# A change to a kernel

A Trainium2 kernel in raw Bass. Each change is traced through the code before it is run; then its result is given, and at the end why.

## The inputs

From the reference program:

~~~python
D_MODEL = 1024
BATCH = 1
SEQ = 256
DEPTH = 1
MEM_LEN = 256
MLA_NOPE = 128
MLA_ROPE = 64
MLA_V = 128
MLA_HEADS = D_MODEL // MLA_V
MLA_KV_RANK = 256
GLA_HEADS = 4
GLA_DK = D_MODEL // 2 // GLA_HEADS
GLA_DV = D_MODEL // GLA_HEADS
GLA_GATE_RANK = 16
GLA_GATE_NORMALIZER = 16.0
GLA_CHUNK = 64
MEM_HEADS = 4
MEM_DQK = 64
MEM_DV = D_MODEL // MEM_HEADS
N_BRANCHES = 3
D_FF = 4 * D_MODEL
ATTN_BLOCK = 128
ROPE_THETA = 10000.0
EPS = 1e-6
IN_SPLITS = (
    MLA_HEADS * (MLA_NOPE + MLA_ROPE),
    MLA_KV_RANK,
    MLA_ROPE,
    GLA_HEADS * GLA_DK,
    GLA_HEADS * GLA_DK,
    GLA_HEADS * GLA_DV,
    GLA_GATE_RANK,
    GLA_HEADS * GLA_DV,
    MEM_HEADS * MEM_DQK,
    N_BRANCHES * D_MODEL,
)
D_IN = sum(IN_SPLITS)
SSM_WIDTH = D_MODEL
SSM_GROUP = 16
SSM_GROUPS = SSM_WIDTH // SSM_GROUP
SSM_STATE = 64
SSM_CHUNK = 128
DT_MIN = 1e-3
DT_MAX = 1e-1
HEAD_DIM = 64
HEADS_PER_GROUP = D_MODEL // 128
DILATED_GROUPS = ((128, 1), (512, 4), (2048, 16))
def setup_inputs(seed=0):
    out = dict(first_inputs(seed))
    for name, value in second_inputs(seed + 1).items():
        if name != "x":
            out[name + "_2"] = value
    return out
def setup_inputs(seed=0):
    import zlib
    import numpy as np
    out = dict(_drawn_inputs(seed))
    spreads = {}
    factors = {'g_mix': 4.056,
     'b_gate': 8.0,
     'g_ckv': 8.0,
     'g_q_nope': 8.0,
     'g_k_nope': 8.0,
     'g_q_rope': 8.0,
     'g_k_rope': 8.0,
     'b_gla_gate': 8.0,
     'g_gla_out': 8.0,
     'g_mem': 8.0,
     'g_q_mem': 8.0,
     'g_k_mem': 8.0,
     'g_ffn': 3.342,
     'norm_w_2': 8.0,
     'lam_re_2': 64.0,
     'lam_im_2': 64.0,
     'log_dt_2': 64.0,
     'b_re_2': 64.0,
     'b_im_2': 64.0,
     'c_re_2': 64.0,
     'c_im_2': 64.0,
     'q_norm_w_2': 8.0,
     'k_norm_w_2': 8.0}
    for name, (base, spread) in spreads.items():
        noise = np.random.default_rng([zlib.crc32(name.encode()), seed]).standard_normal(out[name].shape)
        drawn = base * np.exp(spread * noise) if base else spread * noise
        out[name] = __import__('jax').numpy.asarray(drawn.astype(out[name].dtype))
    for name, factor in factors.items():
        out[name] = (out[name] * factor).astype(out[name].dtype)
    return out
~~~

## The kernel

This version passes the check below. Parts that the changes do not touch are left out, as marked.

~~~python
from contextlib import ExitStack
import concourse.bass as bass
from concourse import mybir
import numpy as np
F32 = mybir.dt.float32
I32 = mybir.dt.int32
ACT = mybir.ActivationFunctionType
ALU = mybir.AluOpType
AX = mybir.AxisListType
P = 128
SEQ = 256
TT = SEQ // P
DM = 1024
KD = DM // P
EPS = 1e-6
MH, NOPE, ROPE, DV = 8, 128, 64, 128
QW = NOPE + ROPE
RANK = 256
GH, GK, GV, GR = 4, 128, 256, 16
EH, EQ, EV = 4, 64, 256
FF = 4 * DM
C_Q = 0
C_CKV = MH * QW
C_GQ = C_CKV + RANK + ROPE
C_GK = C_GQ + GH * GK
C_GV = C_GK + GH * GK
C_GA = C_GV + GH * GV
C_GR = C_GA + GR
# ... lines 29 to 32 left out
CH = 128
NDIL, DH, DD = 3, 8, 64
# ... lines 35 to 37 left out
C_ZS = DM
C_DQ = 2 * DM
C_DK = C_DQ + NDIL * DW
C_DVV = C_DK + NDIL * DW
# ... lines 42 to 47 stand in the diff
TWO_PI_A = 6.28125
TWO_PI_B = 0.0019350051879882812
TWO_PI_C = 3.019916e-07
PI_IN = 3.1415925
ROOT_BITS = float(0x5f3759df)
COLS = {}
for _name, _n in (("g_mix", 8), ("g_mem", 8), ("g_ffn", 8), ("norm_w_2", 8), ("g_ckv", 2), ("g_q_nope", 1),
                  ("g_k_nope", 1), ("b_gla_gate", 4), ("d_skip_2", 8)):
    COLS[_name] = (sum(n for _, n in COLS.values()), _n)
NCOLS = sum(n for _, n in COLS.values())
# ... lines 58 to 64 stand in the diff
T_DQK = T_B + 4 + 12
T_M = T_DQK + 24 + 4
SCORES = 37
RG, MV, GT, UP = 3, 4, 5, 6
DK = UP + 4
RS = DK + 1
RA, GLU, SO, WP = RS + 1, RS + 2, RS + 3, RS + 4
NG = WP + 1
# ... lines 73 to 82 stand in the diff
    out += halves(GT, C_GATE)
    j = [(f"gate{i}", "w_in", C_GATE + 512 * i, 512) for i in (4, 5, 2, 3)]
    j += [(f"wo{i}", "w_o", 512 * i, 512) for i in range(2)]
    out += [(n, n, w, 0, DM, c, m) for n, w, c, m in j]
    for i in range(4):
        out += halves(UP + i, DM * i, "w_up")
# ... lines 89 to 92 left out
    j += [("za", "w_in_2", C_ZA, DW)]
# ... lines 94 to 96 left out
    out += halves(DK, C_DK + DW, "w_in_2")
    out += halves(RS, C_RS, "w_in_2") + halves(RA, C_RA, "w_in_2") + halves(GLU, 0, "w_glu_2")
    out += [(f"ao{i}", f"ao{i}", "w_attn_out_2", 0, DW, 512 * i, 512) for i in range(2)]
    return out + halves(SO, 0, "w_ssm_out_2") + halves(WP, 0, "w_o_2")
JOBS = jobs_table()
JOB = {job[0]: n for n, job in enumerate(JOBS)}
OUTS = list(dict.fromkeys(job[1] for job in JOBS if job[1] != "down"))
# ... lines 104 to 108 left out
LAST_JOB = {job[1]: job[0] for job in JOBS}
FIRST_JOB = {job[1]: job[0] for job in reversed(JOBS)}
BY_TOKENS = (("gate2", "gate3"), ("wo0", "wo1"), ("us0", "us1"))
HALVES = []
for _job in JOBS:
    _pair = next((x for x in BY_TOKENS if _job[0] in x), None)
    if _job[1][:-1] in GROUPS:
        continue
    if _job[1] == "down":
        HALVES.append((_job[0], 1))
    elif _pair is None:
        HALVES += [(_job[0], 0), (_job[0], 1)]
    elif _job[0] == _pair[0]:
# ... lines 122 to 135 stand in the diff
    "score_ready": "TensorE: banks of scores, values or states", "score_taken": "those banks out of PSUM",
    "act_step": "ScalarE's own", "dve_step": "VectorE's own", "pool_step": "GpSimd's own",
    "group_product": "TensorE: products of the groups of seven, in order", "group_act": "ScalarE: Q1 and Q5 copied, first block out",
    "group_rows": "sums of a group's rows", "group_sums": "sums of a group's weights: T1, T3, T2, T4",
    "second_out": "blocks made of sums alone", "group_z": "Q5 less Q7 out of PSUM", "first_out": "Q6 and the second block out of PSUM", "last_out": "the third block out of PSUM",
    "one_ready": "the column of ones", "x_ss": "squares of a tile of x", "mem_ss": "squares of a tile of the memory",
    "x_rows": "normalised tiles of x", "mem_rows": "normalised tiles of the memory", "ckv_rows": "tiles of the latent",
    "kpe_rows": "rotated key, twice", "key_zero": "GpSimd: zeros beside the rotated key, then beside the memory's keys", "q_rows": "queries without rotation", "qpe_rows": "rotated queries",
    "k_rows": "keys without rotation", "m_rows": "memory attention's queries, then keys",
    "dqk_rows": "one group's queries or keys of the dilated attention",
    "dk_squared": "ScalarE: squares of the last two groups' keys, third group first",
# ... lines 147 to 149 left out
    "gate_ln": "ScalarE: ln(1 + exp(-|x|)) of the forget gates", "silu_sig": "ScalarE: sigmoids of a tile's output gates",
    "silu_done": "a tile's output gates times their sigmoids", "level_diff": "exponents of a level",
    "level_exp": "ScalarE: decays of a level", "level_ready": "decayed queries and keys of a level",
    "amat": "lanes of the products within a tile",
    "gate_in": "a tile of one of the last two gates, biased", "gate_sig": "ScalarE: sigmoids of a gate, or of its tile",
    "y_rows": "a tile's half of the gated sum", "residual": "a tile's half of x with a branch's output added",
    "ff_ready": "ScalarE: blocks of squared rows of the feed-forward", "rows_mixed": "a group's sums of squared rows",
# ... lines 157 to 163 stand in the diff
    "u2_late": "ScalarE: their second half",
    "h_ready": "halves of two tiles of states", "ssm_ready": "TensorE: tiles of state space outputs",
    "ssm_taken": "those tiles out of PSUM", "z_silu": "gates times their sigmoids",
    "gelu_z": "argument of the gelu's sigmoid", "gelu_sig": "ScalarE: that sigmoid", "gelu_ready": "halves of the gelu",
    "gates_ready": "ScalarE: sigmoids of both gates, attention's first", "glu_sig": "ScalarE: sigmoids of the glu's blocks",
    "yss": "blocks of the gated state space output",
    "m_sum": "a tile's half of the gated sum", "last_right": "right half of Q7 of the last group out of PSUM", "result": "a tile's half of the result",
}
def done(name, half):
    return HALVES.index((name, half)) + 1
def taken(name):
    own = {"wo0": ("residual", 3), "wo1": ("residual", 4),
           "gate2": ("gate_in", 3), "gate3": ("gate_in", 4)}
    for i, g in enumerate(GROUPS):
        own[g + "a"], own[g + "b"] = ("first_out", i + 1), ("last_out", i + 1)
    if name in own:
        return own[name]
    by_dve = name in BY_DVE
    return ("taken_dve" if by_dve else "taken_act",
            sum(o not in own and (o in BY_DVE) == by_dve for o in OUTS[:OUTS.index(name) + 1]))
def act_at(i, n):
    return 3 * i + n - max(i - SO, 0) - (i > GT)
def product_at(i, q):
    return 7 * i + ORDERS[i].index(q) + 1
def squared_blocks(g):
    return 4 * (g // 2) + (3 if g % 2 else 4)
def build(nc, d, out):
    with ExitStack() as ctx:
        def sb(name, shape, dt=F32):
            return ctx.enter_context(nc.sbuf_tensor(name, shape, dt))
        sems = {name: ctx.enter_context(nc.semaphore(name)) for name in SEMAPHORES}
        def sem(name):
            return sems[name]
        ident = sb("ident", [P, P])
        masks = sb("masks", [P, 1 + NDIL, SEQ])
        pcol = sb("pcol", [P, NCOLS])
        prow = sb("prow", [NCOLS, P])
        inv = sb("inv", [P, 40])
        ring = sb("ring", [P, RING, KD * 512])
        hT = sb("hT", [P, KD, SEQ])
        xres = sb("xres", [P, TT, DM])
        st = sb("stats", [P, 400])
        gains = sb("gains", [P, sum(w for _, w in GAINS)])
# ... lines 207 to 213 stand in the diff
        for name, w in GAINS:
            gain[name] = gains[:, at:at + w]
            at += w
# ... lines 217 to 240 left out
        ckv = a1(640)
# ... lines 242 to 252 left out
        aT = a1(256)
# ... lines 254 to 263 left out
        cs = a2(ST * 2 * CH)
        hup = a2(8192)
        m0 = a2(256)
        lane = a2(12 * ST)
        cc = a2(4096)
        bt = a2(4096); c_turned = bt[:, 0:2048]
        work_at = a2.at
        xn2 = a2(2048)
        bexp = a2(4096)
        a2(2048)
# ... lines 274 to 279 stand in the diff
        assert mixed.at <= a2.at
        mixed_rows = arena[:, mixed.at - 2048:mixed.at]
        powers = [[a2(ST) for _ in range(2)] for _ in range(7)]
        tmp_cs = hT[:, :, :].rearrange("p k n -> p (k n)")
        a3 = Place(ST * 2 * CH)
        uT = a3(2048)
        zs = a3(2048); xn3 = zs
        za = a3(1024)
        vd = a3(3072)
        assert a3.at <= ST * 2 * CH + 8192
# ... lines 290 to 292 left out
        hst = arena[:, work_at:work_at + 8 * 512]
# ... lines 294 to 301 left out
        assert a4.at <= ST * 2 * CH
# ... lines 303 to 314 left out
        pair = [ctx.enter_context(nc.psum_tensor(f"pair{i}", [P, 1024], F32)) for i in range(2)]
        bank = {k: [ctx.enter_context(nc.psum_tensor(f"{k}{i}", [P, 512], F32)) for i in range(2)]
                for k in ("turned", "score")}
        m0_bank = bank["score"][0]
        first, second = (pair[OUTS.index(f"g{UP + 3}{x}") % 2] for x in "ab")
        product = {1: bank["turned"][0][:, :], 2: first[:, 0:512], 3: first[:, 512:1024], 4: bank["score"][1][:, :], 5: second[:, 0:512],
                   6: second[:, 512:1024], 7: bank["score"][0][:, :]}
        def quarters(g):
            r = hup[:, 1024 * g:1024 * g + 1024].rearrange("p (k t) -> p k t", t=SEQ)
            slot = STREAMED.index(JOB[f"down{g}"]) % RING
            w = ring[:, slot, :].rearrange("p (k n) -> p k n", n=DM)
            rows = [r[:, 0:2, 0:P], r[:, 2:4, 0:P], r[:, 0:2, P:SEQ], r[:, 2:4, P:SEQ]]
            weights = [w[:, 0:2, 0:512], w[:, 0:2, 512:DM], w[:, 2:4, 0:512], w[:, 2:4, 512:DM]]
# ... lines 328 to 330 left out
        def group(i):
# ... lines 332 to 335 left out
            if i < DK:
# ... lines 337 to 339 left out
                rows = sum_rows[i] if i < UP else up_rows
            else:
                t2, t3 = tail_t2[i].rearrange("p (k n) -> p k n", n=512), b12
                rows = tail_rows[i]
# ... lines 344 to 355 left out
        def by_tokens(x):
            x3 = x.rearrange("p (t c) -> p t c", c=DM)
            return [x3[:, t, 512 * n:512 * n + 512] for t in range(TT) for n in range(2)]
        def by_channels(x):
            x3 = x.rearrange("p (c t) -> p c t", t=SEQ)
            return [x3[:, 4 * n:4 * n + 4, P * t:P * t + P] for t in range(TT) for n in range(2)]
# ... lines 362 to 364 left out
        def stacks(i):
            u4 = uT.rearrange("p (m c s) -> p m c s", c=CH, s=2)
            v4 = u2.rearrange("p (m h c) -> p m h c", h=2, c=CH)
# ... lines 368 to 376 left out
        def _(sp):
            def rows_of(names):
                for name in names:
                    a, n = COLS[name]
                    sp.dma_start(prow[a:a + n, :], d[name].rearrange("o (a b) -> (o a) b", b=P)).then_inc(sem("rows_in"), 16)
            def constants_of_rows():
                sp.dma_start(inv[:, :], d["c_inv"]).then_inc(sem("consts_in"), 16)
                for i, name in enumerate(("positions", "positions_2")):
                    for t in range(TT):
                        sp.dma_start(posi[:, TT * i + t:TT * i + t + 1],
                                     d[name][:, P * t:P * t + P].rearrange("o (p a) -> (o p) a", a=1)).then_inc(sem("consts_in"), 16)
                sp.dma_start(wgate[0:GR, :], d["w_gla_gate"][0]).then_inc(sem("consts_in"), 16)
                for name, w in GAINS:
                    src = d[name].rearrange("o a b -> o (a b)") if len(d[name].shape) == 3 else d[name]
                    sp.dma_start(gain[name], src.to_broadcast([P, w])).then_inc(sem("consts_in"), 16)
            sp.dma_start(xres[:, 0, :], d["x"][0, 0:P, :]).then_inc(sem("x_in0"), 16)
            sp.dma_start(xres[:, 1, :], d["x"][0, P:2 * P, :]).then_inc(sem("x_in1"), 16)
            rows_of(list(COLS)[4:])
            for n, j in enumerate(STREAMED):
                name, _, w, r0, rows, c0, cols = JOBS[j]
                slot = n % RING
                if n == 1:
                    sp.wait_ge(sem("x_in1"), 16)
                if n == RING:
                    constants_of_rows()
                if n == 2:
# ... lines 403 to 414 stand in the diff
                sp.wait_ge(sem("result"), n + 1)
                sp.dma_start(out[0, P * t:P * t + P, c:c + w], xres[:, t, c:c + w]).then_inc(sem("stored"), 16)
            sp.wait_ge(sem("stored"), 80)
        @block.gpsimd
        def _(pool):
# ... lines 420 to 426 left out
            pool.wait_ge(sem("weights2"), 16)
            pool.dma_start(masks[:, :, :], d["c_masks"]).then_inc(sem("masks_in"), 16)
            pool.dma_start(levels.rearrange("p (l n) -> p l n", n=32), d["c_levels"]).then_inc(sem("masks_in"), 16)
            for n, i in enumerate(GATES):
# ... lines 431 to 436 left out
                elif n >= 4:
                    pool.wait_ge(sem("taken_dve"), taken(f"gate{GATES[n - 2]}")[1])
# ... lines 439 to 447 left out
                    pool.dma_start(cnat[:, 1024 * i:1024 * i + 1024].rearrange("p (j h n) -> p j h n", h=2, n=SN)[:, :, half, :],
                                   d[name][0].rearrange("(j g) c n -> (g c) j n", g=8)).then_inc(sem("ssm_in"), 16)
            pool.dma_start(srow[0:ST, 0:128], d["lam_re_2"][0].rearrange("(j a) n -> j (a n)", a=2)).then_inc(sem("ssm_in"), 16)
# ... lines 451 to 456 stand in the diff
            for i in range(2):
                for a in range(2):
                    pool.tensor_copy(bx[64 * a:64 * a + 64, i, :, 1, SP_ * a:SP_ * a + SP_],
# ... lines 460 to 462 left out
        def _(act):
# ... lines 464 to 468 left out
            def arrived(name, half=1):
                act.wait_ge(sem("half_done"), done(LAST_JOB[name], half))
                return pair[OUTS.index(name) % 2]
            def take(name, dst, func=ACT.Copy, scale=1.0, cols=512):
                for t in range(TT):
                    p = arrived(name, 1 if name in SPLIT_TOKENS else t)
                    ins = act.activation(dst(t), p[:, 512 * t:512 * t + cols], func, scale=scale)
                ins.then_inc(sem("taken_act"), 1)
            def turned(dst, n, scale=None, rows=P):
                i = n_turn[0]
                n_turn[0] += 1
                act.wait_ge(sem("turned_ready"), i + 1)
                src = bank["turned"][i % 2][0:rows, 0:n]
                if scale is None:
                    act.activation(dst, src, ACT.Copy).then_inc(sem("turned_taken"), 1)
                else:
                    w = n // len(scale)
                    for k, s in enumerate(scale):
                        ins = act.activation(dst[:, w * k:w * k + w], src[:, w * k:w * k + w], ACT.Copy, scale=s)
                    ins.then_inc(sem("turned_taken"), 1)
# ... lines 489 to 492 left out
            def row_norm(t, src, lo, name, sink):
                act.activation(sink, src, ACT.Square, accum_out=st[:, 280 + lo // 2 + t:281 + lo // 2 + t]).then_inc(sem(name + "_ss"), 1)
                squared[name] = squared.get(name, 0) + 1
                act.wait_ge(sem(name + "_ss"), squared[name])
            def turned_keys(halves, n):
# ... lines 498 to 500 left out
                for e, dst in enumerate(halves):
                    r = slice(64 * e, 64 * e + 64)
                    ins = act.activation(dst[r, :], bank["turned"][i % 2][r, 0:n], ACT.Copy)
                ins.then_inc(sem("turned_taken"), 1)
            def turned_rows(t, dst, gain_name=None, blocks=(0, 1)):
                for g in blocks:
# ... lines 507 to 509 left out
                    src = bank["turned"][i % 2][:, :].rearrange("p (k n) -> p k n", n=P)
                    if gain_name is None:
                        ins = act.activation(dst[:, 4 * g:4 * g + 4, P * t:P * t + P], src, ACT.Copy)
                    else:
                        for k in range(4):
                            ins = act.activation(dst[:, 4 * g + k, P * t:P * t + P], src[:, k, :], ACT.Copy,
# ... lines 516 to 518 left out
            def group_copy(i, q):
                act.wait_ge(sem("group_product"), product_at(i, q))
                if i:
                    act.wait_ge(sem("second_out"), i)
                if i >= DK and q == 1:
                    act.wait_ge(sem("last_out"), i)
                act.activation(temporaries(i)[q == 5], group(i)[0][1 if q == 1 else 3], ACT.Copy).then_inc(sem("group_act"), 1)
            def group_first(i, dst, scale=1.0):
                act.wait_ge(sem("group_product"), product_at(i, 2))
                src = group(i)[0][1]
                if len(dst.shape) == 3:
                    src = src.rearrange("p (c t) -> p c t", t=P)
                act.activation(dst, src, ACT.Relu if UP <= i < DK else ACT.Copy, scale=scale).then_inc(sem("group_act"), 1)
            def square_first(i):
                group_first(i, quarter_of_hidden(i, 0))
# ... lines 534 to 546 left out
            turned(pcol[:, :], NCOLS)
            act.wait_ge(sem("turned_taken"), 1)
            for t in range(TT):
                turned_rows(t, hT, "g_mix")
            act.wait_ge(sem("mem_in"), 16)
# ... lines 552 to 558 stand in the diff
            qg3, kg3 = (x.rearrange("p (c s) -> p c s", s=SEQ) for x in (qgT, kgT))
            group_first(0, qg3[:, :, 0:P], GK ** -0.5)
            turned_rows(1, memT3, "g_mem")
            act.wait_ge(sem("angle"), 1)
            link(act.activation(rope[:, 1, :, :], rope[:, 1, :, :], ACT.Sin))
# ... lines 564 to 577 stand in the diff
            act.activation(dec, dec, ACT.Ln, bias=1.0).then_inc(sem("gate_ln"), 1)
            take("q2", lambda t: q3[:, t, 1024:1536])
            k3 = kv_tok.rearrange("p (t c) -> p t c", c=MH * (NOPE + DV))
            k_squared = knT.rearrange("p (t h c) -> p t h c", t=TT, c=NOPE)
            for i in range(4):
                for t in range(TT):
                    p = arrived(f"kv{i}", t)
                    act.activation(k3[:, t, 512 * i:512 * i + 512], p[:, 512 * t:512 * t + 512], ACT.Copy)
                    keys = p[:, 512 * t:512 * t + 512].rearrange("p (h c) -> p h c", c=NOPE + DV)[:, :, 0:NOPE]
                    ins = act.activation(k_squared[:, t, 2 * i:2 * i + 2, :], keys, ACT.Square)
                ins.then_inc(sem("taken_act"), 1)
            for g in range(2):
                turned(qnT[:, 512 * g:512 * g + 512], 512, [col("g_q_nope")])
            vg3 = vg.rearrange("p (t c) -> p t c", c=DM)
            group_copy(2, 1)
            for g in range(2, 4):
                turned(qnT[:, 512 * g:512 * g + 512], 512, [col("g_q_nope")])
            group_copy(2, 5)
            for g in range(2):
                turned(qpT[:, 512 * g:512 * g + 512], 512)
            group_first(2, vg3[:, 0, 0:512])
            for g in range(4):
                turned(knT[:, 512 * g:512 * g + 512], 512, [col("g_k_nope")])
# ... lines 601 to 612 left out
            for h in range(MH + 2):
                if h == 1:
                    group_copy(RG, 1)
                    group_copy(RG, 5)
                if h == 2:
                    group_first(RG, by_tokens(r_gla)[0])
                if h == 7:
                    take("mq", lambda t: mq3[:, t, :], cols=256)
                if h == 9:
                    take("mk", lambda t: mk3[:, t, :], cols=256)
                    group_copy(MV, 1)
                    group_copy(MV, 5)
                if 1 <= h <= MH:
                    turned(softT[:, 512 * ((h - 1) % 2):512 * ((h - 1) % 2) + 384], 384)
# ... lines 627 to 637 left out
            def gate_sigmoid(n, half=None):
# ... lines 639 to 642 left out
                else:
                    act.wait_ge(sem("taken_dve"), taken(f"gate{GATES[n]}")[1])
# ... lines 645 to 705 left out
            for i in range(2):
# ... lines 707 to 711 left out
                ins.then_inc(sem("taken_act"), 1)
            act.wait_ge(sem("taken_act"), taken("us1")[1])
# ... lines 714 to 719 left out
            for i in range(2):
# ... lines 721 to 727 left out
                ins.then_inc(sem("taken_act"), 1)
# ... lines 729 to 734 left out
            ins.then_inc(sem("taken_act"), 1)
# ... lines 736 to 740 left out
            for n, name in enumerate(("dq0", "dq1", "dq2", "dk0")):
# ... lines 742 to 747 left out
                ins.then_inc(sem("taken_act"), 1)
# ... lines 749 to 802 left out
        def _(dve):
# ... lines 804 to 808 left out
            def step(ins):
                count[0] += 1
                ins.then_inc(sem("dve_step"), 1)
            def mark(ins, name):
                own[name] = own.get(name, 0) + 1
                ins.then_inc(sem(name), 1)
                dve.wait_ge(sem(name), own[name])
            def arrived(name, half=1):
                dve.wait_ge(sem("half_done"), done(LAST_JOB[name], half))
                return pair[OUTS.index(name) % 2]
# ... lines 819 to 858 left out
            def weights_in(name):
                n = STREAMED.index(JOB[name])
                dve.wait_ge(sem(f"weights{n % RING}"), 16 * (n // RING + 1))
# ... lines 862 to 954 left out
            dve.wait_ge(sem("taken_act"), taken("ckv")[1])
            ck = ckv.rearrange("p (t c) -> p t c", c=RANK + ROPE)
# ... lines 957 to 987 left out
            def q_squares(h0, h1):
                for t in range(TT):
                    qt = q_tok[:, MH * QW * t + QW * h0:MH * QW * t + QW * h1]
                    sq = junk[:, 0:QW * (h1 - h0)]
                    if h1 == MH:
                        dve.wait_ge(sem("taken_act"), taken("q2")[1])
# ... lines 994 to 1031 left out
            dve.wait_ge(sem("taken_act"), taken("kv3")[1])
# ... lines 1033 to 1069 left out
            def m_squares(i):
                dve.wait_ge(sem("taken_act"), taken(("mq", "mk")[i])[1])
# ... lines 1072 to 1299 left out
            dve.wait_ge(sem("turned_taken"), T_LANE)
# ... lines 1301 to 1319 left out
            def c_times_f(i):
                if i == 0:
                    dve.wait_ge(sem("turned_taken"), T_C)
                    dve.wait_ge(sem("c_zero"), 1)
# ... lines 1324 to 1336 left out
            def c_times_step():
                ta, tb = (mixed_rows[:, 1024 * i:1024 * i + 1024].rearrange("p (j c) -> p j c", c=32) for i in range(2))
                for i in range(2):
                    step(tt(ta, cv[:, 1, 0], (ar, ai)[i], ALU.mult))
# ... lines 1341 to 1351 left out
            def mix(g):
# ... lines 1353 to 1356 left out
                step(tt(s3, a21, a11, ALU.subtract))
# ... lines 1358 to 1360 left out
                n = STREAMED.index(JOB[f"down{g}"])
                dve.wait_ge(sem(f"weights{n % RING}"), 16 * (n // RING + 1))
# ... lines 1363 to 1373 left out
            for i in range(UP, UP + 4):
# ... lines 1375 to 1377 left out
                if i == UP:
                    c_times_f(0)
                if i == UP + 1:
# ... lines 1381 to 1387 stand in the diff
                group_z(i)
                group_t4(i)
                group_middle(i, *hidden(i))
# ... lines 1391 to 1398 left out
            c4 = cs.rearrange("p (j r t) -> p j r t", r=2, t=CH)
            every, low, high = slice(0, ST), slice(0, ST // 2), slice(ST // 2, ST)
# ... lines 1401 to 1403 left out
            def turns_real(n, js):
                w = js.stop - js.start
                a, b = ((hst if js is high else tmp_cs)[:, 1024 * i:1024 * i + w * n].rearrange("p (j t) -> p j t", t=n) for i in range(2))
                er, ei = (bc(x[:, js].unsqueeze(2), [P, w, n]) for x in powers[n.bit_length() - 1])
                step(tt(a, c4[:, js, 0, 0:n], er, ALU.mult))
                link(tt(b, c4[:, js, 1, 0:n], ei, ALU.mult))
                link(tt(c4[:, js, 0, n:2 * n], a, b, ALU.subtract))
            def turns_imag(n, js):
                w = js.stop - js.start
                a, b = ((hst if js is high else tmp_cs)[:, 1024 * i:1024 * i + w * n].rearrange("p (j t) -> p j t", t=n) for i in range(2))
                er, ei = (bc(x[:, js].unsqueeze(2), [P, w, n]) for x in powers[n.bit_length() - 1])
                step(tt(a, c4[:, js, 0, 0:n], ei, ALU.mult))
# ... lines 1416 to 1461 left out
            def z_silu(z):
                dve.wait_ge(sem("taken_act"), taken(z)[1])
                x = za if z == "za" else zs[:, 1024 * int(z[2]):1024 * int(z[2]) + 1024]
                mark(tt(x, x, raw, ALU.mult), "z_silu")
            def dqk_squares(n, squares, at):
                if n < 4:
                    dve.wait_ge(sem("taken_act"), taken(("dq0", "dq1", "dq2", "dk0")[n])[1])
# ... lines 1469 to 1492 left out
            dve.wait_ge(sem("taken_act"), taken("us0")[1])
# ... lines 1494 to 1633 left out
            def gated(dst, src, r, name=None):
# ... lines 1635 to 1657 left out
            gated(w, h[4], rs4[2], "last_out")
# ... lines 1659 to 1677 left out
            for n, p in enumerate((h[4], h[1])):
                dve.wait_ge(sem("group_product"), product_at(WP, 4) + n)
                right = slice(256 * n, 256 * n + 256)
                mark(tt(x4[2][:, right], p[:, right], x4[2][:, right], ALU.add), "result")
        @block.tensor
        def _(pe):
            n_unit = {"turned": 0, "score": 0}
# ... lines 1685 to 1691 left out
            def turn(name, blocks):
                b = unit("turned")
                a = 0
                for x in blocks:
                    rows = x.shape[0]
                    ins = pe.transpose(b[0:x.shape[1], a:a + rows], x, ident[0:rows, 0:rows])
                    a += rows
                ins.then_inc(sem("turned_ready"), 1)
                turned_at[name] = n_unit["turned"]
            def is_turned(name):
                pe.wait_ge(sem("turned_taken"), turned_at[name])
            def matmuls(name, half):
# ... lines 1704 to 1714 stand in the diff
                    act_ = lambda k: memT[:, SEQ * k:SEQ * k + SEQ]
                elif o.startswith("ao"):
                    act_ = lambda k: yaT[:, SEQ * k:SEQ * k + SEQ]
                else:
                    act_ = lambda k: hT[:, k, :]
                if o in SPLIT_TOKENS:
                    return [(p[:, SEQ * c + P * half:SEQ * c + P * half + P], ws[:, k, P * c:P * c + P],
                             act_(k)[:, P * half:P * half + P], k == 0, k == nk - 1) for c in range(4) for k in range(nk)]
                if cols < P:
                    return [(p[0:cols, 0:SEQ], ws[:, k, :], act_(k), k == 0, k == nk - 1)
                            for k in range(nk // 2 * half, nk // 2 * (half + 1))]
                if o in CHANNEL_MAJOR:
                    return [(p[:, SEQ * c:SEQ * c + SEQ], ws[:, k, P * c:P * c + P], act_(k), k == 0, k == nk - 1)
                            for c in (2 * half, 2 * half + 1) for k in range(nk)]
                return [(p[:, 512 * half:512 * half + cols], act_(k)[:, P * half:P * half + P], ws[:, k, :], k == 0, k == nk - 1) for k in range(nk)]
            finished = [0]
            def half_job(name, half, sub=0, of=1):
                j = JOB[name]
                o = JOBS[j][1]
                if half == 0 and sub == 0:
                    if JOBS[j][2]:
                        n = STREAMED.index(j)
                        pe.wait_ge(sem(f"weights{n % RING}"), 16 * (n // RING + 1))
                    i = OUTS.index(o)
                    if i >= 2 and FIRST_JOB[o] == name:
                        by, v = taken(OUTS[i - 2])
# ... lines 1741 to 1743 left out
                lo, hi = n * sub // of, n * (sub + 1) // of
                for o_, s, m, a, b in mm[lo:hi]:
                    ins = pe.matmul(o_, s, m, start=a, stop=b)
                if sub == of - 1:
# ... lines 1748 to 1752 left out
            def job(name):
                half_job(name, 0)
                half_job(name, 1)
# ... lines 1756 to 1759 left out
            def turn_rows(name, x, t, blocks=(0, 1)):
                for g in blocks:
                    turn(name, [x[:, DM * t + P * k:DM * t + P * k + P] for k in range(4 * g, 4 * g + 4)])
# ... lines 1763 to 1765 left out
            def group_multiply(i, q, channels=False, sub=0, of=1):
                h, (a11, a12, a21, a22), (b11, b12, b21, b22), (s1, s2, s3, s4), (t2, t3) = group(i)
                a, b = OUTS.index(f"g{i}a"), OUTS.index(f"g{i}b")
                def came(name):
                    n = STREAMED.index(JOB[name])
                    pe.wait_ge(sem(f"weights{n % RING}"), 16 * (n // RING + 1))
# ... lines 1772 to 1775 left out
                def free(out):
                    by, v = taken(out)
                    pe.wait_ge(sem(by), v)
                bank_, rows, weights = {1: (1, a11, b11), 5: (3, s1, t2), 2: (1, a12, b21), 7: (4, s3, t3), 3: (3, s4, b22),
# ... lines 1780 to 1806 left out
                if channels:
                    for c in range(4 * sub // of, 4 * (sub + 1) // of):
                        for k in range(4):
                            ins = pe.matmul(h[bank_][:, P * c:P * c + P], weights[:, k, P * c:P * c + P], rows[:, k, :],
                                            start=not onto and c == 0 and k == 0, stop=k == 3, skip_group_check=True)
                else:
                    for k in range(4 * sub // of, 4 * (sub + 1) // of):
                        ins = pe.matmul(h[bank_], rows[:, k, :], weights[:, k, :], start=not onto and k == 0, stop=k == 3,
                                        skip_group_check=True)
                if sub == of - 1:
# ... lines 1817 to 1821 left out
            turn("cols", [prow[:, :]])
            for _n in range(3):
                pe.matmul(bank["score"][0][:, 0:P], ident[:, :], ident[:, :], start=True, stop=True)
            pe.wait_ge(sem("x_rows"), 1)
# ... lines 1826 to 1831 stand in the diff
            is_turned("x first")
            half_job("ckv", 0, 1, 2)
            is_turned("x")
            half_job("ckv", 1)
            group_multiply(0, 1, True)
            group_multiply(0, 5, True)
            pe.wait_ge(sem("mem_rows"), 1)
            turn_rows("mem", mem_tok, 0)
            group_multiply(0, 2, True)
            pe.wait_ge(sem("mem_rows"), 2)
# ... lines 1842 to 1858 stand in the diff
            is_turned("ckv")
            for i in range(4):
                job(f"kv{i}")
            q16 = q_tok.rearrange("p (t h c) -> p t h c", t=TT, c=QW)
            k16 = kv_tok.rearrange("p (t h c) -> p t h c", t=TT, c=NOPE + DV)
            def turn_heads(name, x, g):
                turn(name, [x[:, t, h, 0:NOPE] for h in (2 * g, 2 * g + 1) for t in range(TT)])
# ... lines 1866 to 1868 left out
            group_multiply(2, 1)
            for g in range(2, 4):
                turn_heads("qn", q16, g)
            group_multiply(2, 5)
            pe.wait_ge(sem("qpe_rows"), 1)
            for g in range(2):
                turn("qp", ktiles(qpe, MH * ROPE)[4 * g:4 * g + 4])
            group_multiply(2, 2)
# ... lines 1877 to 1879 left out
            group_multiply(2, 7)
            for g in range(2, 4):
                turn_heads("kn", k16, g)
            for q in (3, 6):
                group_multiply(2, q)
            is_turned("kn")
            pe.wait_ge(sem("key_zero"), 2)
            for h in range(MH + 2):
                if h == 0:
                    group_multiply(2, 4)
                elif h < 5:
                    for q in ((1, 5), (2, 7), (3, 6), (4,))[h - 1]:
                        group_multiply(RG, q)
                elif h < 9:
                    fill(["mq", "mk"], h - 5, 2)
                else:
                    group_multiply(MV, 1)
                    group_multiply(MV, 5)
# ... lines 1898 to 2026 left out
            pe.wait_ge(sem("ab_ready"), 2)
# ... lines 2028 to 2047 left out
            def multiply(q, g):
                (a11, a12, _, a22), (b11, b12, b21, b22), (s1, s2, s3, s4), (t2, t3, t4) = quarters(g)
                rows, weights = {1: (a11, b11), 2: (a12, b21), 3: (s4, b22), 4: (a22, t4), 5: (s1, b12), 6: (s2, t2), 7: (s3, t3)}[q]
# ... lines 2051 to 2058 left out
            pe.wait_ge(sem("turned_taken"), n_unit["turned"])
            pe.wait_ge(sem("m0_taken"), 1)
            for g in range(6):
                n = STREAMED.index(JOB[f"down{g}"])
                pe.wait_ge(sem("ff_ready"), squared_blocks(g))
                pe.wait_ge(sem(f"weights{n % RING}"), 16 * (n // RING + 1))
                multiply(1, g)
                if g == 0:
                    by, v = taken(f"g{UP + 3}a")
# ... lines 2068 to 2075 left out
                if g == 0:
                    by, v = taken(f"g{UP + 3}b")
# ... lines 2078 to 2081 left out
            n = STREAMED.index(JOB["down6"])
            pe.wait_ge(sem(f"weights{n % RING}"), 16 * (n // RING + 1))
# ... lines 2084 to 2091 left out
            n = STREAMED.index(JOB["down7"])
            pe.wait_ge(sem(f"weights{n % RING}"), 16 * (n // RING + 1))
# ... lines 2094 to 2103 left out
            is_turned("x")
            half_job("us0", 0)
            pe.wait_ge(sem("x_rows"), 6)
            turn_rows("x", xn3, 1)
            half_job("us1", 0)
            is_turned("x")
            half_job("us0", 1)
            half_job("us1", 1)
            def states(m):
                b = bank["turned"][m % 2]
                pe.wait_ge(sem("h_ready"), 4 * m + 4)
                if m >= 2:
# ... lines 2116 to 2131 stand in the diff
            def drive(m):
                two = [unit("score") for _ in range(2)]
                for h in range(2):
                    for i in range(2):
                        for k, b in enumerate(two):
                            r = slice(64 * k, 64 * k + 64)
                            n = 2 * m + h
                            ins = pe.matmul(b[:, 256 * h + P * i:256 * h + P * i + P], bt[r, 2048 * i + P * n:2048 * i + P * n + P],
                                            u2[r, CH * n:CH * n + CH], start=True, stop=True)
                            if h and i:
                                ins.then_inc(sem("score_ready"), 1)
            early = ["dv0", "dv1", "dv2", "zs0", "zs1", "za", "dq0", "dq1"]
            pe.wait_ge(sem("turned_taken"), n_unit["turned"])
            pe.wait_ge(sem("m0_taken"), 1)
# ... lines 2146 to 2162 left out
            def turn_dqk(n):
                pe.wait_ge(sem("dqk_rows"), n + 1)
                for k in range(2):
                    turn(f"dqk{n}", ktiles(raws[n % 2][0], DW)[4 * k:4 * k + 4])
            pe.wait_ge(sem("ssm_taken"), 8)
            for n, name in enumerate(("dq2", "dk0")):
                turn_dqk(n)
                job(name)
            turn_dqk(2)
            for q in (1, 5, 2):
                group_multiply(DK, q)
            turn_dqk(3)
            for q in (7, 3, 6, 4):
                group_multiply(DK, q)
            for q in (1, 5, 2, 7):
                group_multiply(RS, q)
# ... lines 2179 to 2271 left out
def constants():
    p, k = np.arange(P)[:, None], np.arange(SEQ)[None, :]
    back = P + p - k
    masks = [np.where(back >= 0, 0.0, NEG)]
# ... lines 2276 to 2307 left out
~~~

## The check

Each version is built for the chip and then run in the instruction-level simulator with its race detector on. The run must end, and the outputs must be finite and agree with the reference within bounds. A version can fail by a data race, a semaphore race, a deadlock, NaN or inf, wrong values, a read of memory that it has not written, or a refusal by the build. The simulator fills memory that was never written with NaN and refuses most reads of bytes that still belong to an earlier tile.

## Change 1, to the kernel above

~~~diff
--- before.py
+++ after.py
@@ -42,6 +42,7 @@
 C_ZA = C_DVV + NDIL * DW
 C_RS = C_ZA + DW
 C_RA = C_RS + DM
+FIRST = RANK + ROPE + GR
 RING = 3
 NEG = -1e30
 ROUND = 12582912.0
@@ -58,7 +59,7 @@
 GAINS = (("g_q_rope", 64), ("g_k_rope", 64), ("g_q_mem", 64), ("g_k_mem", 64), ("g_gla_out", 256),
          ("q_norm_w_2", 192), ("k_norm_w_2", 192))
 LEVELS = (64, 32, 16, 8, 4, 2, 1)
-T_LANE = 40
+T_LANE = 41
 T_C = T_LANE + 6
 T_X = T_C + 2
 T_B = T_X + 8
@@ -73,10 +74,9 @@
 def jobs_table():
     def halves(g, c0, w="w_in"):
         return [(f"g{g}{'xy'[i]}", f"g{g}{'ab'[i]}", w, 512 * i, 512, c0, DM) for i in range(2)]
-    out = [("ckv", "ckv", "w_in", 0, DM, C_CKV, RANK + ROPE)] + halves(0, C_GQ)
-    out += [("ga", "ga", "w_in", 0, DM, C_GA, GR)] + halves(1, C_Q)
+    out = [("ckv", "ckv", "w_in", 0, DM, C_CKV, FIRST)] + halves(0, C_GQ) + halves(1, C_Q)
     out += [("gg", "gg", None, 0, DM, 0, 0), ("q2", "q2", "w_in", 0, DM, C_Q + 1024, 512)]
-    out += [(f"kv{i}", f"kv{i}", "w_ukv", 0, RANK, 512 * i, 512) for i in range(4)]
+    out += [(f"kv{i}", f"kv{i}", None if i else "w_ukv", 0, RANK, 512 * i, 512 if i else 2048) for i in range(4)]
     out += halves(2, C_GV)
     out += halves(RG, C_GR)
     out += [("mq", "mq", "w_in", 0, DM, C_MQ, 256), ("mk", "mk", "w_mem_kv", 0, DM, 0, 256)] + halves(MV, 256, "w_mem_kv")
@@ -122,14 +122,14 @@
         HALVES += [(_n, _t) for _t in range(2) for _n in _pair]
 BY_DVE = {"gg", "wo0", "wo1", "ao0", "ao1"} | {f"gate{i}" for i in range(2, 6)}
 SPLIT_TOKENS = ("us0", "us1")
-CHANNEL_MAJOR = {"ga", "us0", "us1", "zs0", "zs1", "za"}
+CHANNEL_MAJOR = {"us0", "us1", "zs0", "zs1", "za"}
 STREAMED = [n for n, job in enumerate(JOBS) if job[2]]
 GATES = (0, 1, 4, 5, 2, 3)
 SEMAPHORES = {
     "x_in0": "first tile of x", "x_in1": "second tile of x", "mem_in": "the memory", "ident_in": "the identity",
     "rows_in": "parameters that become columns", "consts_in": "gains, positions and the gate's weight", "masks_in": "masks and levels",
     "bgate0": "bias of the even gates", "bgate1": "bias of the odd gates", "ssm_in": "state space parameters",
-    "weights0": "weights in slot 0", "weights1": "weights in slot 1", "weights2": "weights in slot 2",
+    "weights0": "weights in slot 0", "weights1": "weights in slot 1", "weights2": "weights in slot 2", "ga_in": "the forget gate's first weights, behind the latent's",
     "stored": "tiles of the result in DRAM",
     "half_done": "TensorE: halves of jobs", "taken_act": "ScalarE: outputs out of PSUM", "taken_dve": "outputs out of PSUM",
     "turned_ready": "TensorE: groups of transposes", "turned_taken": "ScalarE: groups of transposes out of PSUM",
@@ -157,7 +157,7 @@
     "weights_mixed": "a group's sums of weights, in two parts", "product": "TensorE: products of the last groups",
     "bexp_ready": "GpSimd: B spread over its group's channels", "dt_ready": "ScalarE: exp(log dt)",
     "theta": "angle and log of the modulus", "trig": "ScalarE: cosine, sine and modulus", "lane_rows": "lane parameters",
-    "ab_ready": "halves of the step times B", "mixer_out": "gated linear attention's output, normalised", "c_zero": "GpSimd: C zeroed",
+    "ab_ready": "halves of the step times B", "mixer_out": "gated linear attention's output, normalised", "c_zero": "GpSimd: C zeroed, then the places of B times C",
     "c_ready": "quarters of C times f", "ca_ready": "halves of that times the step",
     "m0_ready": "TensorE: B times C, by group", "m0_taken": "that product out of PSUM",
     "u_ready": "state space inputs, even and odd steps stacked", "u2_ready": "first half of those stacks",
@@ -207,7 +207,7 @@
         rope = sb("rope", [P, 2, TT, 40])
         posi = sb("posi", [P, 2 * TT], I32)
         posf = sb("posf", [P, 2 * TT])
-        carry = sb("carry", [P, 4])
+        a_tok = sb("a_tok", [P, TT * GR])
         AR = 33860
         arena = sb("arena", [P, AR])
         gain, at = {}, 0
@@ -274,6 +274,8 @@
         cnat, bnat, srow, tmp_c = arena[:, 4096:6144], arena[:, 13312:14336], arena[:, 6144:7680], arena[:, 2048:4096]
         up_t3, up_t2, up_rows = cs[:, 0:2048], cs[:, 2048:4096], cs[:, 4096:6144]
         up_q1, up_q5, up_z, up_v = (cs[:, 6144 + 512 * i:6656 + 512 * i] for i in range(4))
+        m0_at = [gains[:, P * m:P * m + P] for m in range(4)] + [masks[:, 0, P * m:P * m + P] for m in range(2)] \
+            + [m0[:, P * m:P * m + P] for m in range(2)]
         mixed = Place(work_at)
         wmix = [[mixed(1024) for _ in range(3)] for _ in range(2)]
         rmix = [[mixed(256) for _ in range(4)] for _ in range(2)]
@@ -403,12 +405,16 @@
                     sp.dma_start(mem_tok.rearrange("p (t c) -> p t c", c=DM),
                                  d["mem"][0].rearrange("(t p) c -> p t c", p=P)).then_inc(sem("mem_in"), 16)
                 if n >= RING:
-                    before = JOBS[STREAMED[n - RING]][0]
+                    before = JOBS[STREAMED[n - RING]][0].replace("kv0", "kv3")
                     if before[:-1] in GROUPS:
                         sp.wait_ge(sem("group_product"), product_at(GROUPS.index(before[:-1]), 7 if before[-1] == "x" else 4))
                     else:
                         sp.wait_ge(sem("half_done"), done(before, 1))
                 dst = ring[:, slot, 0:rows // P * cols].rearrange("p (k n) -> p k n", n=cols)
+                if name == "ckv":
+                    sp.dma_start(dst[:, :, 0:RANK + ROPE], d[w][0, :, c0:c0 + RANK + ROPE].rearrange("(k p) n -> p k n", p=P)).then_inc(sem(f"weights{slot}"), 16)
+                    sp.dma_start(dst[:, :, RANK + ROPE:FIRST], d[w][0, :, C_GA:C_GA + GR].rearrange("(k p) n -> p k n", p=P)).then_inc(sem("ga_in"), 16)
+                    continue
                 src = d[w][0, r0:r0 + rows, c0:c0 + cols].rearrange("(k p) n -> p k n", p=P)
                 sp.dma_start(dst, src).then_inc(sem(f"weights{slot}"), 16)
             for n, (t, c, w) in enumerate(((0, 0, 512), (0, 512, 512), (1, 512, 512), (1, 0, 256), (1, 256, 256))):
@@ -451,6 +457,8 @@
             pool.dma_start(srow[0:ST, 128:256], d["lam_im_2"][0].rearrange("(j a) n -> j (a n)", a=2)).then_inc(sem("ssm_in"), 16)
             pool.dma_start(srow[0:ST, 256:258], d["log_dt_2"][0:1, :].rearrange("o (j a) -> (o j) a", a=2)).then_inc(sem("ssm_in"), 16)
             pool.memset(cc, 0.0).then_inc(sem("c_zero"), 1)
+            for x in (gains[:, 0:512], masks[:, 0, :], m0):
+                pool.memset(x, 0.0).then_inc(sem("c_zero"), 1)
             pool.wait_ge(sem("mixer_out"), 1)
             link(pool.memset(bexp, 0.0))
             pool.wait_ge(sem("ssm_in"), 16 * 9)
@@ -552,7 +560,11 @@
             for t in range(TT):
                 row_norm(t, mem_tok[:, DM * t:DM * t + DM], 4, "mem", junk)
             ck = ckv.rearrange("p (t c) -> p t c", c=RANK + ROPE)
-            take("ckv", lambda t: ck[:, t, :], cols=RANK + ROPE)
+            for t in range(TT):
+                p = arrived("ckv", t)
+                act.activation(ck[:, t, :], p[:, 512 * t:512 * t + RANK + ROPE], ACT.Copy)
+                ins = act.activation(a_tok[:, GR * t:GR * t + GR], p[:, 512 * t + RANK + ROPE:512 * t + FIRST], ACT.Copy)
+            ins.then_inc(sem("taken_act"), 1)
             group_copy(0, 1)
             turned_rows(0, memT3, "g_mem")
             group_copy(0, 5)
@@ -564,14 +576,13 @@
             act.activation(rope[:, 0, :, :], rope[:, 0, :, :], ACT.Sin).then_inc(sem("rope_ready"), 1)
             act.wait_ge(sem("last_out"), 1)
             act.activation(qg3[:, :, P:SEQ], qg3[:, :, P:SEQ], ACT.Copy, scale=GK ** -0.5)
-            p = arrived("ga")
-            act.activation(aT[0:GR, :], p[0:GR, 0:SEQ], ACT.Copy).then_inc(sem("taken_act"), 1)
             q3 = q_tok.rearrange("p (t c) -> p t c", c=MH * QW)
             group_copy(1, 1)
+            turned(aT[0:GR, :], SEQ, rows=GR)
+            group_copy(1, 5)
+            group_first(1, q3[:, 0, 0:512])
             turned(ckvT, 512, [col("g_ckv", 0), col("g_ckv", 1)])
             turned_keys((kpeT[:, 0:SEQ], kpeT[:, SEQ:2 * SEQ]), SEQ)
-            group_copy(1, 5)
-            group_first(1, q3[:, 0, 0:512])
             act.wait_ge(sem("taken_dve"), taken("gg")[1])
             link(act.activation(dec, bT, ACT.Abs))
             link(act.activation(dec, dec, ACT.Exp, scale=-1.0))
@@ -1381,7 +1392,14 @@
                     c_times_step()
                 if i == UP + 2:
                     dve.wait_ge(sem("m0_ready"), 1)
-                    mark(dve.tensor_copy(m0, m0_bank[:, 0:256]), "m0_taken")
+                    dve.wait_ge(sem("c_zero"), 4)
+                    for k in range(4):
+                        q = slice(32 * k, 32 * k + 32)
+                        for lo, x in ((0, gains[q, 0:512]), (128, masks[q, 0, :]), (192, m0[q, :])):
+                            x3 = x.rearrange("p (m c) -> p m c", c=P)
+                            n = 32 * x3.shape[1]
+                            ins = dve.tensor_copy(x3[:, :, q], m0_bank[q, lo:lo + n].rearrange("p (m c) -> p m c", c=32))
+                            step(ins) if (k, lo) != (3, 192) else mark(ins, "m0_taken")
                 if i == UP + 3:
                     dve.wait_ge(sem("turned_taken"), T_B)
                     mix(0)
@@ -1704,11 +1722,15 @@
                 j = JOB[name]
                 _, o, w, r0, rows, c0, cols = JOBS[j]
                 p = pair[OUTS.index(o) % 2]
-                if w is None:
+                if o == "gg":
                     return [(p[:, SEQ * h:SEQ * h + SEQ], wgate[0:GR, P * h:P * h + P], aT[0:GR, :], True, True)
                             for h in (2 * half, 2 * half + 1)]
                 nk = rows // P
-                ws = ring[:, STREAMED.index(j) % RING, 0:nk * cols].rearrange("p (k n) -> p k n", n=cols)
+                if o.startswith("kv"):
+                    ws = ring[:, STREAMED.index(JOB["kv0"]) % RING, :].rearrange("p (k n) -> p k n", n=2048)[:, :, c0:c0 + 512]
+                    cols = 512
+                else:
+                    ws = ring[:, STREAMED.index(j) % RING, 0:nk * cols].rearrange("p (k n) -> p k n", n=cols)
                 if o.startswith("kv"):
                     act_ = lambda k: ckvT[:, SEQ * k:SEQ * k + SEQ]
                 elif o == "mk":
@@ -1826,6 +1848,7 @@
             turn_rows("x low", xn1, 0, (0,))
             turn_rows("x first", xn1, 0, (1,))
             is_turned("x low")
+            pe.wait_ge(sem("ga_in"), 16)
             half_job("ckv", 0, 0, 2)
             pe.wait_ge(sem("x_rows"), 2)
             turn_rows("x", xn1, 1)
@@ -1842,17 +1865,20 @@
             turn_rows("mem", mem_tok, 1)
             for q in (7, 3, 6, 4):
                 group_multiply(0, q, True)
-            job("ga")
             group_multiply(1, 1)
+            pe.wait_ge(sem("taken_act"), taken("ckv")[1])
+            turn("ga", [a_tok[:, GR * t:GR * t + GR] for t in range(TT)])
             group_multiply(1, 5)
+            group_multiply(1, 2)
             pe.wait_ge(sem("ckv_rows"), 2)
             ck = ckv.rearrange("p (t c) -> p t c", c=RANK + ROPE)
             turn("ckv", [ck[:, t, P * k:P * k + P] for k in range(2) for t in range(TT)])
-            pe.wait_ge(sem("kpe_rows"), 2)
+            group_multiply(1, 7)
+            pe.wait_ge(sem("kpe_rows"), 4)
             turn("kpe", [kpe[:, P * t:P * t + P] for t in range(TT)])
-            for q in (2, 7, 3, 6, 4):
+            for q in (3, 6, 4):
                 group_multiply(1, q)
-            pe.wait_ge(sem("taken_act"), taken("ga")[1])
+            is_turned("ga")
             pe.wait_ge(sem("consts_in"), 16 * (6 + len(GAINS)))
             job("gg")
             job("q2")
@@ -2116,16 +2142,14 @@
                     pe.wait_ge(sem("ssm_taken"), m - 1)
                 even = uT[:, SEQ * m:SEQ * m + SEQ].rearrange("p (c s) -> p s c", s=2)[:, 0, :]
                 lanes = [slice(32 * k, 32 * k + 32) for k in range(4)]
+                pe.matmul(b[:, 0:CH], m0_at[m], even, start=True, stop=False, skip_group_check=True)
                 for e in (1, 0):
-                    if e == 0:
-                        for q in lanes:
-                            pe.matmul(b[q, 0:CH], m0[q, 32 * m:32 * m + 32], even[q], start=True, stop=False, skip_group_check=True)
                     for i in range(2):
                         for k, q in enumerate(lanes):
                             a = 2048 * e + 1024 * i + 32 * (4 * m + k)
                             h = 512 * ((2 * m + k % 2) % 8) + 256 * (k // 2) + CH * i
                             if e:
-                                ins = pe.matmul(b[q, CH:2 * CH], cc[:, a:a + 32], hst[:, h:h + CH], start=i == 0, stop=i == 1)
+                                ins = pe.matmul(b[q, CH:2 * CH], cc[:, a:a + 32], hst[:, h:h + CH], start=False, stop=i == 1, skip_group_check=True)
                             else:
                                 ins = pe.matmul(b[q, 1:CH], cc[:, a:a + 32], hst[:, h:h + CH - 1], start=False, stop=i == 1, skip_group_check=True)
                 ins.then_inc(sem("ssm_ready"), 1)
~~~

### Trace

1. The diff, in order.
 - `FIRST = RANK + ROPE + GR` is new. `T_LANE` goes from 40 to 41.
 - `jobs_table`: `ga` goes, `ckv` takes `FIRST` columns, and `kv0` streams all of `w_ukv`.
 - `CHANNEL_MAJOR` loses `ga`. `ga_in` is added and the text of `c_zero` changes.
 - `carry` becomes `a_tok`.
 - `m0_at` lays eight 128x128 blocks in `gains`, `masks[:,0]` and `m0`.
 - sync: the release name for `kv0`, and two DMAs for `ckv`.
 - gpsimd: three more memsets.
 - ScalarE: `take("ckv")` is expanded, and the forget gate's turn replaces `arrived("ga")`.
 - VectorE: twelve copies replace one copy of `m0`.
 - TensorE: `matmuls` for kv, a `ga_in` wait, a new `turn("ga")`, reordered products of group 1, the `kpe_rows` wait 2 -> 4, and a new `states`.

2. Does the wider first job fit? 336 columns times 8 is 2688 of the slot's 4096 floats. Outputs are columns 0..335 and 512..847 of a pair, one per 2 KiB bank. The two DMAs write columns 0..319 and 320..335 and signal `weights0` and `ga_in`. TensorE waits for both before the first `ckv` product, so this closes.

3. kv weights: 256 rows are nk = 2, and 2 x 2048 = 4096 floats, exactly a slot. `c0` is 0, 512, 1024, 1536, and the slice `[:, :, c0:c0+512]` stays inside. Only `kv0` is in `STREAMED`. The others have `JOBS[j][2]` None and skip the weights wait, while the earlier `kv0` wait holds on the same queue. Could sync refill the slot too early? `.replace("kv0", "kv3")` makes it wait for `done("kv3", 1)`, the last reader. Closed.

4. The test `w is None` became `o == "gg"`, so kv1..kv3 no longer take the gate's branch. `OUTS` loses one entry, so pair parities shift from g1a on. The job code and `product` compute them from `OUTS.index`. For `gg` the index is 5 and its predecessor is g1a, whose `first_out` reaches 2 once group 1's second block is out. ScalarE's `taken_act` count drops by one at `ga`, and `taken` drops by the same. Closed in the printed lines.

5. The new transpose: `a_tok` is 2 x 16 columns, written per tile by ScalarE, with `taken_act` on the last copy. TensorE waits for `taken("ckv")`, which is 1. Each `[128,16]` block lands in `b[0:16, a:a+128]`, 256 columns in all. `turned(aT[0:GR, :], SEQ, rows=GR)` matches. Unit order on TensorE is mem, ga, ckv, kpe. ScalarE takes mem, ga, ckv, keys. One added unit explains 40 -> 41. `is_turned("ga")` guards `gg`. Closed.

6. Product order on TensorE is 1, 5, 2, 7, 3, 6, 4, the same sequence as before with turns between. ScalarE takes Q1, ga, Q5, the first block, ckv, then the keys. TensorE can issue all of its units in that order without waiting for a later ScalarE action, given the `kpe` wait.

7. That wait is `pe.wait_ge(sem("kpe_rows"), 4)`, formerly 2. Who increments to 4? No hunk changes VectorE between its `ckv` wait and the rotation. The semaphore text stays "rotated key, twice". The passing code reads both tiles, `kpe[:, P * t:P * t + P]` for t = 0, 1, after a wait for 2. Each tile has 128 columns, which are the 64-wide rotated key two times, so two increments fit one copy of both tiles per half. Could there be four increments, with the old wait too low and `ckv_rows` covering the rest? The producers lie in the left-out lines, so this cannot be excluded outright, but nothing printed supports it. If the total is 2, TensorE never issues `turn("kpe")`. Then products 3, 6, 4 of group 1, `gg` and every later job are missing. ScalarE stops in `turned_keys`. Sync stops at a slot whose product never comes. Nothing after this wait can raise `kpe_rows`, because the rotation takes `ckv` and `rope`, both earlier.

8. The `m0` blocks. Of the 256 bank columns, 0..127 are m = 0..3, 128..191 are 4 and 5, and 192..255 are 6 and 7. For k = 0, `gains[0:32]` viewed as (4,128), columns 0:32, receives 128 values. A middle piece, k = 2 of masks, writes columns 64:96 of blocks 4 and 5. The last piece (3,192) writes 96:128 of 6 and 7 and marks `m0_taken`. VectorE is the PSUM reader, starts are 0/32/64/96, and the dtype is fp32. ScalarE and VectorE queues are strict FIFO per the Trainium skill's PSUM page. The shape is fine, and the zeros are waited for by `c_zero` 4.

9. In `states`, the first matmul `b[:, 0:CH]` with start=True writes all four quadrants. The PSUM page of the Trainium skill says `first_mm` clears the bits of the whole 2 KiB bank in the written quadrants. Columns 128..255 then have clear bits, so the e = 1, i = 0 products overwrite and i = 1 adds. For e = 0 they add on columns 1..127, where the bits are set. Column 0 keeps the `m0` term. The sums agree with the old form.

10. The memset of `gains[:, 0:512]`: offsets are 64 x 4 = 256, then `g_gla_out` at 256..511, so that gain is erased. The memsets stand before `pool.wait_ge(sem("mixer_out"), 1)`, yet `mixer_out` is the normalised output of the gated linear attention, which presumably reads `g_gla_out`. Could an earlier gpsimd wait cover it? The last printed one is `taken_dve` of gates two places back, up to gate 5, and the lines around it are left out. Is `gates` later than the reads? Not shown. This stays a possible race, later than step 7. `masks[:,0]` and `m0` have the same left-out ordering.

11. Space: `a_tok` is 32 floats against 4, which is 112 bytes more per partition. This is small.

12. Weighing: the raised `kpe_rows` threshold without any changed producer comes first in time and blocks on every schedule if the count stops at 2. The early erasure of `g_gla_out` is second. The forecast is a stop at the `kpe` turn, with the left-out VectorE marks as the remaining doubt.

Verdict before the run: it deadlocks (chance of passing: 32 in 100).

### Result

The version deadlocked.

~~~text
DeadlockException: Deadlock detected!
simulate(): machine quiescent with 19 timeline(s) still parked — deadlock:
  core 0 I-1229: parked on SemWait { wait: SyncWait { sync_type: semaphore, id: 125, ant_name: Some("group_product"), wait_mode: sem_ge_imm, wait_value: Some(13), wait_reg: None }, receive_overhead_ns: 11 }
  core 0 I-223: parked on SemWait { wait: SyncWait { sync_type: semaphore, id: 149, ant_name: Some("mla_scores"), wait_mode: sem_ge_imm, wait_value: Some(8), wait_reg: None }, receive_overhead_ns: 35 }
  core 0 I-350: parked on SemWait { wait: SyncWait { sync_type: semaphore, id: 118, ant_name: Some("turned_ready"), wait_mode: sem_ge_imm, wait_value: Some(12), wait_reg: None }, receive_overhead_ns: 8 }
[cut]
~~~

## Trying a fix

Step 7 found it. Likely ScalarE is the one parked on `turned_ready` 12, the `kpe` unit after 11 for `ckv`; the wait for `group_product` 13 needs products after the 11 issued. The threshold must return to 2. The message is cut.

~~~diff
--- before.py
+++ after.py
@@ -1875,5 +1875,5 @@
             turn("ckv", [ck[:, t, P * k:P * k + P] for k in range(2) for t in range(TT)])
             group_multiply(1, 7)
-            pe.wait_ge(sem("kpe_rows"), 4)
+            pe.wait_ge(sem("kpe_rows"), 2)
             turn("kpe", [kpe[:, P * t:P * t + P] for t in range(TT)])
             for q in (3, 6, 4):
~~~

The wait for 2 passed before the change while it stood ahead of group 1's products 2, 7, 3, 6 and 4, so VectorE reaches that count without them, and `turn("kpe")` can be issued. The later memset of `gains`, which holds `g_gla_out`, stands before the `mixer_out` wait and may show as a race that the deadlock hid. Left-out gpsimd waits may cover it, so passing is more likely than not. Chance of passing: 77 in 100.

The patched version passed the check.

The run confirms that the threshold alone held this version back, since no other line was patched. It was not run on a chip. The patch cures the fault: the wait still comes before `turn("kpe")`, no order is added, and the change keeps its new place for the turn and its other hunks. The forecast's race over `gains` did not show. That left-out gpsimd waits cover it remains a guess.

## Why change 1 failed

The rule is in the code: a `wait_ge` above the total its producers reach before it never passes, and queue order holds back everything behind it. Before the change the threshold was 2, which those marks reached.

The increments stand in left-out lines, so the count is known only from the runs: the versions that wait for 2 pass, so two increments come before the wait, and the deadlocked version shows that four do not. A chip would wait on the same count and hang, as the Trainium skill's page on debugging hangs says of unsatisfiable semaphore waits; not run.

The trace in hindsight. The forecast of a deadlock was right, and step 7 decided it: a raised threshold with no changed producer, and ScalarE stopping in `turned_keys`. It rested on left-out VectorE marks and on the text "rotated key, twice". The result settles its doubt: four increments did not come before the wait. Step 6 had made its result depend on that wait, and step 12 kept the doubt.

Step 10's suspicion about `gains[:, 0:512]` also rested on left-out waits. The patched version has the same memsets and the race detector reported nothing there, so the simulator shows no fault; that settles nothing about the chip. Its offsets recount correctly: 4 x 64 = 256, then `g_gla_out` at 256 to 511.

To carry over. When an edit changes the number in a `wait_ge`, count the increments its producers can make without anything queued behind that wait; if they fall short of the number, the wait stops its queue and everything that depends on it. Where the producers are not shown, untouched producers and the semaphore's own description are evidence for the old total, not proof.
